# PSUM bank assignment and transpose order at the layer boundary, filler matmul counts, and engine choice for splitting the hidden state

A Trainium2 kernel in Tile, reviewed for correctness before it was run.

## The reference

~~~python
import jax, jax.numpy as jnp
from jax import lax
import numpy as np
D_MODEL = 1024
BATCH = 1
SEQ = 512
DEPTH = 2
RET_HEAD_DIM = 128
RET_WIDTH = D_MODEL // 2
RET_HEADS = RET_WIDTH // RET_HEAD_DIM
HGRN_HEAD_DIM = 128
HGRN_WIDTH = D_MODEL - RET_WIDTH
HGRN_HEADS = HGRN_WIDTH // HGRN_HEAD_DIM
MIX_WIDTH = RET_WIDTH + HGRN_WIDTH
IN_WIDTHS = [RET_WIDTH] * 4 + [HGRN_WIDTH] * 5
IN_COLS = sum(IN_WIDTHS)
RET_CHUNK = 128
HGRN_CHUNK = 64
ROPE_BASE = 10000.0
N_EXPERTS = 16
CAPACITY_FACTOR = 2
EXPERT_FF = 1024
NORM_EPS = 1e-6
kernel_name = "hymba_style_retention_hgrn2_expert_choice_encoder"
def rms_normalize(x):
    xf = x.astype(jnp.float32)
    return (xf * lax.rsqrt(jnp.mean(xf * xf, axis=-1, keepdims=True) + NORM_EPS)).astype(x.dtype)
def rms_norm(x, g):
    return rms_normalize(x) * g.astype(x.dtype)
def to_heads(t, n_heads):
    b, s, _ = t.shape
    return t.reshape(b, s, n_heads, -1).transpose(0, 2, 1, 3)
def from_heads(t):
    b, h, s, d = t.shape
    return t.transpose(0, 2, 1, 3).reshape(b, s, h * d)
def to_chunks(t, chunk):
    b, h, s, d = t.shape
    return t.reshape(b, h, s // chunk, chunk, d).transpose(2, 0, 1, 3, 4)
def from_chunks(t):
    n, b, h, c, d = t.shape
    return t.transpose(1, 2, 0, 3, 4).reshape(b, h, n * c, d)
def rotary(x, pos):
    half = x.shape[-1] // 2
    inv_freq = ROPE_BASE ** (-jnp.arange(half, dtype=jnp.float32) / half)
    ang = pos.astype(jnp.float32)[:, None] * inv_freq[None, :]
    cos = jnp.cos(ang).astype(x.dtype)
    sin = jnp.sin(ang).astype(x.dtype)
    x1, x2 = x[..., :half], x[..., half:]
    return jnp.concatenate([x1 * cos - x2 * sin, x1 * sin + x2 * cos], axis=-1)
def retention_scan(q, k, v, log_gamma, include_diag):
    b, h, s, dk = q.shape
    dv = v.shape[-1]
    dt = q.dtype
    L = RET_CHUNK
    t = jnp.arange(L, dtype=jnp.float32)
    diff = t[:, None] - t[None, :]
    mask = (diff >= 0) if include_diag else (diff > 0)
    lg = log_gamma[:, None, None]
    intra_decay = jnp.where(mask, jnp.exp(lg * jnp.maximum(diff, 0.0)), 0.0).astype(dt)
    q_decay = jnp.exp(log_gamma[:, None] * (t + 1.0))[:, :, None].astype(dt)
    k_decay = jnp.exp(log_gamma[:, None] * (L - 1.0 - t))[:, :, None].astype(dt)
    chunk_decay = jnp.exp(log_gamma * L)[:, None, None].astype(dt)
    def step(state, inp):
        qc, kc, vc = inp
        scores = jnp.einsum('bhid,bhjd->bhij', qc, kc) * intra_decay
        out = (jnp.einsum('bhij,bhjv->bhiv', scores, vc)
               + jnp.einsum('bhid,bhdv->bhiv', qc * q_decay, state))
        state = chunk_decay * state + jnp.einsum('bhjd,bhjv->bhdv', kc * k_decay, vc)
        return state, out
    state0 = jnp.zeros((b, h, dk, dv), dt)
    _, out = lax.scan(step, state0, (to_chunks(q, L), to_chunks(k, L), to_chunks(v, L)))
    return from_chunks(out)
def hgrn2_scan(q, k, v, log_f):
    b, h, s, dk = q.shape
    dv = v.shape[-1]
    dt = q.dtype
    L = HGRN_CHUNK
    causal = jnp.tril(jnp.ones((L, L), dtype=bool))[:, :, None]
    def step(state, inp):
        qc, kc, vc, gc = inp
        cum = jnp.cumsum(gc, axis=2)
        rel = jnp.exp(jnp.where(causal, cum[:, :, :, None, :] - cum[:, :, None, :, :], -jnp.inf)).astype(dt)
        scores = jnp.einsum('bhtd,bhsd,bhtsd->bhts', qc, kc, rel)
        out = (jnp.einsum('bhts,bhsv->bhtv', scores, vc)
               + jnp.einsum('bhtd,bhdv->bhtv', qc * jnp.exp(cum).astype(dt), state))
        cum_end = cum[:, :, -1, :]
        k_to_end = kc * jnp.exp(cum_end[:, :, None, :] - cum).astype(dt)
        state = (jnp.exp(cum_end).astype(dt)[..., None] * state
                 + jnp.einsum('bhsd,bhsv->bhdv', k_to_end, vc))
        return state, out
    state0 = jnp.zeros((b, h, dk, dv), dt)
    _, out = lax.scan(step, state0, (to_chunks(q, L), to_chunks(k, L), to_chunks(v, L), to_chunks(log_f, L)))
    return from_chunks(out)
def flip_seq(t):
    return jnp.flip(t, axis=2)
def hybrid_mixer(xn, w_in, ret_g, hgrn_g, w_out, lb):
    b, s, _ = xn.shape
    dt = xn.dtype
    proj = xn @ w_in
    splits = np.cumsum(IN_WIDTHS)[:-1].tolist()
    rq, rk, rv, rg, hq, hf_fwd, hf_bwd, hi, hg = jnp.split(proj, splits, axis=-1)
    pos = jnp.arange(s)
    q = rotary(to_heads(rq, RET_HEADS), pos)
    k = rotary(to_heads(rk, RET_HEADS), pos) * (RET_HEAD_DIM ** -0.5)
    v = to_heads(rv, RET_HEADS)
    log_gamma = jnp.log1p(-(2.0 ** (-5.0 - jnp.arange(RET_HEADS, dtype=jnp.float32))))
    r_out = (retention_scan(q, k, v, log_gamma, True)
             + flip_seq(retention_scan(flip_seq(q), flip_seq(k), flip_seq(v), log_gamma, False)))
    r_out = from_heads(rms_normalize(r_out)) * ret_g.astype(dt) * jax.nn.silu(rg)
    q2 = jax.nn.silu(to_heads(hq, HGRN_HEADS)) * (HGRN_HEAD_DIM ** -0.5)
    v2 = to_heads(hi, HGRN_HEADS)
    def forget(z):
        z = z.astype(jnp.float32)
        if lb is None:
            return jax.nn.log_sigmoid(z), jax.nn.sigmoid(-z).astype(dt)
        lbh = lb.astype(jnp.float32).reshape(HGRN_HEADS, 1, HGRN_HEAD_DIM)
        f = lbh + (1.0 - lbh) * jax.nn.sigmoid(z)
        return jnp.log(f), ((1.0 - lbh) * jax.nn.sigmoid(-z)).astype(dt)
    logf_f, k_f = forget(to_heads(hf_fwd, HGRN_HEADS))
    logf_b, k_b = forget(to_heads(hf_bwd, HGRN_HEADS))
    h_out = (hgrn2_scan(q2, k_f, v2, logf_f)
             + flip_seq(hgrn2_scan(flip_seq(q2), flip_seq(k_b), flip_seq(v2), flip_seq(logf_b))))
    h_out = rms_norm(from_heads(h_out), hgrn_g) * jax.nn.silu(hg)
    return jnp.concatenate([r_out, h_out], axis=-1) @ w_out
def expert_choice_ffn(xn, w_router, w_gate, w_up, w_down):
    b, s, d = xn.shape
    cap = CAPACITY_FACTOR * s // N_EXPERTS
    affinity = jax.nn.softmax((xn @ w_router).astype(jnp.float32), axis=-1)
    gate, idx = lax.top_k(jnp.swapaxes(affinity, 1, 2), cap)
    xe = jax.vmap(lambda xb, ib: xb[ib])(xn, idx)
    hid = (jax.nn.silu(jnp.einsum('becd,edf->becf', xe, w_gate))
           * jnp.einsum('becd,edf->becf', xe, w_up))
    ye = jnp.einsum('becf,efd->becd', hid, w_down) * gate[..., None].astype(xn.dtype)
    return jax.vmap(lambda yb, ib: jnp.zeros((s, d), yb.dtype).at[ib.reshape(-1)].add(yb.reshape(-1, d)))(ye, idx)
def setup_inputs(seed: int = 0) -> dict:
    key = jax.random.key(seed)
    ks = jax.random.split(key, 14)
    f32 = jnp.float32
    x = jax.random.normal(ks[0], (BATCH, SEQ, D_MODEL), f32)
    norm1_g = 1.0 + 0.02 * jax.random.normal(ks[1], (DEPTH, D_MODEL), f32)
    w_in = jax.random.normal(ks[2], (DEPTH, D_MODEL, IN_COLS), f32) * D_MODEL ** -0.5
    ret_norm_g = 1.0 + 0.02 * jax.random.normal(ks[3], (DEPTH, RET_WIDTH), f32)
    hgrn_norm_g = 1.0 + 0.02 * jax.random.normal(ks[4], (DEPTH, HGRN_WIDTH), f32)
    w_out = jax.random.normal(ks[5], (DEPTH, MIX_WIDTH, D_MODEL), f32) * MIX_WIDTH ** -0.5
    lower_bounds = 0.1 * jax.random.normal(ks[6], (DEPTH, HGRN_WIDTH), f32)
    norm2_g = 1.0 + 0.02 * jax.random.normal(ks[7], (DEPTH, D_MODEL), f32)
    w_router = jax.random.normal(ks[8], (DEPTH, D_MODEL, N_EXPERTS), f32) * D_MODEL ** -0.5
    w_gate = jax.random.normal(ks[9], (DEPTH, N_EXPERTS, D_MODEL, EXPERT_FF), f32) * D_MODEL ** -0.5
    w_up = jax.random.normal(ks[10], (DEPTH, N_EXPERTS, D_MODEL, EXPERT_FF), f32) * D_MODEL ** -0.5
    w_down = jax.random.normal(ks[11], (DEPTH, N_EXPERTS, EXPERT_FF, D_MODEL), f32) * EXPERT_FF ** -0.5
    final_norm_g = 1.0 + 0.02 * jax.random.normal(ks[12], (D_MODEL,), f32)
    return {"x": x, "norm1_g": norm1_g, "w_in": w_in, "ret_norm_g": ret_norm_g,
            "hgrn_norm_g": hgrn_norm_g, "w_out": w_out, "lower_bounds": lower_bounds,
            "norm2_g": norm2_g, "w_router": w_router, "w_gate": w_gate, "w_up": w_up,
            "w_down": w_down, "final_norm_g": final_norm_g}
def reference(x, norm1_g, w_in, ret_norm_g, hgrn_norm_g, w_out, lower_bounds,
              norm2_g, w_router, w_gate, w_up, w_down, final_norm_g):
    lbs = jax.nn.softmax(lower_bounds.astype(jnp.float32), axis=0)
    lbs = jnp.cumsum(lbs, axis=0) - lbs[0]
    h = x
    for layer in range(DEPTH):
        lb = lbs[layer] if layer > 0 else None
        h = h + hybrid_mixer(rms_norm(h, norm1_g[layer]), w_in[layer], ret_norm_g[layer],
                             hgrn_norm_g[layer], w_out[layer], lb)
        h = h + expert_choice_ffn(rms_norm(h, norm2_g[layer]), w_router[layer],
                                  w_gate[layer], w_up[layer], w_down[layer])
    return rms_norm(h, final_norm_g)
_drawn_inputs = setup_inputs
def setup_inputs(seed=0):
    import zlib
    import numpy as np
    out = dict(_drawn_inputs(seed))
    spreads = {}
    factors = {'ret_norm_g': 8.966,
     'hgrn_norm_g': 8.664,
     'lower_bounds': 7.022,
     'final_norm_g': 8.324,
     'norm2_g': 4.857}
    for name, (base, spread) in spreads.items():
        noise = np.random.default_rng([zlib.crc32(name.encode()), seed]).standard_normal(out[name].shape)
        drawn = base * np.exp(spread * noise) if base else spread * noise
        out[name] = __import__('jax').numpy.asarray(drawn.astype(out[name].dtype))
    for name, factor in factors.items():
        out[name] = (out[name] * factor).astype(out[name].dtype)
    return out
~~~

## The kernel before

This version passed the check below.

Parts that the change does not touch are left out, as marked.

~~~python
from collections import deque
from contextlib import ExitStack
import numpy as np
import concourse.bass as bass
import concourse.tile as tile
from concourse import mybir
F32 = mybir.dt.float32
F32R = mybir.dt.float32r
BF = mybir.dt.bfloat16
U8 = mybir.dt.uint8
AF = mybir.ActivationFunctionType
OP = mybir.AluOpType
P = 128
S = 512
D = 1024
NT = S // P
ND = D // P
NH = 4
DEPTH = 2
NE = 16
CAP = 64
EPS = 1e-6
LEVELS = (2, 4, 8, 16, 32, 64)
N_SLOTS = 22
PIECES = ((0, 512), (512, 256), (768, 256))
# ... lines 26 to 56 left out
class Kernel:
    def __init__(self, ctx, tc, a, out, depth=DEPTH, dump=None):
        self.tc, self.nc, self.a, self.out = tc, tc.nc, a, out
        self.depth, self.dump = depth, dump or {}
        pool = lambda name, bufs, **k: ctx.enter_context(tc.tile_pool(name=name, bufs=bufs, **k))
# ... lines 62 to 74 left out
    def slot(self, shape, dt=F32):
# ... lines 76 to 79 left out
        t = self.sp.tile([P] + list(shape), dt, tag=f"s{i}", name=f"s{i}_{self.n}")
# ... lines 81 to 86 left out
    def tmp2(self, dt=F32, shape=(512,)):
        self.n += 1
        return self.t2.tile([P] + list(shape), dt, tag="t2", name=f"t2_{self.n}")
    def tmp4(self, shape=(1024,), dt=F32):
        self.n += 1
        return self.t4.tile([P] + list(shape), dt, tag="t4", name=f"t4_{self.n}")
    def small(self, shape, dt=F32, tag=None, bufs=None):
        self.n += 1
        tag = tag or "sm" + "x".join(map(str, shape))
        return self.sm.tile([P] + list(shape), dt, tag=tag, name=f"sm_{self.n}", bufs=bufs)
    def pj(self):
        self.n += 1
        return self.ps.tile([P, 512], F32, tag="pj", name=f"pj_{self.n}", bufs=4)
    def pb(self):
        self.n += 1
        return self.ps.tile([P, 512], F32, tag="pb", name=f"pb_{self.n}", bufs=4)
# ... lines 103 to 139 left out
    def pump(self, until=None, ahead=99, kinds=None):
        while self.wq:
            if until is None:
                if not self.free or self.early() >= self.EARLY or kinds and self.wq[0][0][0] not in kinds or \
                        sum(1 for k in self.loaded if not kinds or k[0] in kinds) >= ahead:
                    return
            key = self.wq[0][0]
            self.load(*self.wq.popleft())
            if key == until:
                return
    def load(self, key, src, shape):
        t = self.slot(shape)
        for i, part in enumerate(src if isinstance(src, list) else [src]):
            dst = t[:, i] if isinstance(src, list) else t
            self.nc.sync.dma_start(dst if len(part.shape) > 2 or isinstance(src, list) else dst.rearrange("p k c -> p (k c)"), part)
        self.loaded[key] = t
    def early(self):
        return sum(1 for k in self.loaded if k[1] > self.layer)
    def take(self, key):
        if key not in self.loaded:
            self.pump(until=key)
        return self.loaded.pop(key)
    def consts(self):
        nc, a, cp = self.nc, self.a, self.cp
        self.rows = self.tmp2(shape=(P,))[:16]
        nc.sync.dma_start(self.rows, a["norm1_g"].rearrange("l (h p) -> (l h) p", p=P))
        self.ident = cp.tile([P, P], F32, name="ident")
        nc.sync.dma_start(self.ident, a["ident"])
        self.eps = cp.tile([P, 1], F32, name="eps")
        nc.vector.memset(self.eps, EPS)
        self.root()
        self.pick = cp.tile([P, 2, NH + 32], F32, name="pick")
# ... lines 172 to 174 left out
    def norm_gain(self):
        nc = self.nc
        pt = self.pb()
        nc.tensor.transpose(pt[:, :16], self.rows, self.ident[:16, :16])
        self.cols1 = self.cp.tile([P, 16], F32, name="cols1")
        nc.vector.tensor_copy(self.cols1, pt[:, :16])
# ... lines 181 to 186 left out
    def more_consts(self):
        nc, a, cp = self.nc, self.a, self.cp
        q = nc.gpsimd
        pt = self.pb()
        nc.tensor.transpose(pt[:, :24], self.rows, self.ident[:24, :24])
        for i in range(2):
            nc.tensor.transpose(pt[:, 24 + 8 * i:32 + 8 * i], self.rows2[:, self.apart(0, i)], self.ident[:8, :8])
        self.cols = cp.tile([P, 40], F32, name="cols")
        nc.vector.tensor_copy(self.cols[:, :24], pt[:, :24])
        nc.vector.tensor_copy(self.cols[:, 24:].rearrange("p (j two) -> p two j", two=2),
                              pt[:, 24:40].rearrange("p (two j) -> p two j", two=2))
        self.lmask = cp.tile([P, len(LEVELS), P], U8, name="lmask")
        lm = self.tmp4([len(LEVELS), P])
        q.dma_start(lm, a["lmask"])
        nc.gpsimd.tensor_copy(self.lmask, lm)
        for nm, shape in (("slots", [CAP]), ("sel", [NH + 1 + NT]), ("two", [P]), ("fold", [NE]), ("dec_k", [NH, 2])):
            t = cp.tile([P] + shape, F32, name=nm)
            setattr(self, nm, t)
            q.dma_start(t, a[nm])
        turns = self.tmp2(shape=(P + 2,))
        nc.gpsimd.memset(turns, 0.0)
        nc.gpsimd.memset(self.view(turns, 1, [[2, P // 2 + 1]]), 1.0)
        self.parity = cp.tile([P, P + 2], F32R, name="parity")
        nc.gpsimd.tensor_copy(self.parity, turns)
        self.selR = cp.tile([P, NH + 1], F32R, name="selR")
        nc.gpsimd.tensor_copy(self.selR, self.sel[:, :NH + 1])
        u = self.tmp2(shape=(P,))
        q.dma_start(u, a["upto"])
        self.upto, self.all = cp.tile([P, P], BF, name="upto"), cp.tile([P, P], BF, name="all")
        nc.gpsimd.tensor_copy(self.upto, u)
        nc.gpsimd.memset(self.all, 1.0)
        self.lower_bound()
    def lower_bound(self):
        nc, cp = self.nc, self.cp
        lb = cp.tile([P, 8, 4], F32, name="lbwork")
        l0, l1 = self.cols[:, 16:20], self.cols[:, 20:24]
        v = nc.vector
        v.tensor_tensor(lb[:, 0], l0, l1, op=OP.max)
        v.tensor_tensor(lb[:, 1], l0, lb[:, 0], op=OP.subtract)
        v.tensor_tensor(lb[:, 2], l1, lb[:, 0], op=OP.subtract)
        nc.scalar.activation(lb[:, 1:3], lb[:, 1:3], AF.Exp)
        v.tensor_tensor(lb[:, 3], lb[:, 1], lb[:, 2], op=OP.add)
# ... lines 229 to 231 left out
        v.tensor_tensor(lb[:, 5], lb[:, 1], lb[:, 2], op=OP.add)
        v.tensor_tensor(lb[:, 6], lb[:, 5], lb[:, 1], op=OP.subtract)
        v.tensor_scalar(lb[:, 7], lb[:, 6], -1.0, 1.0, op0=OP.mult, op1=OP.add)
        self.lb, self.omlb = lb[:, 6], lb[:, 7]
# ... lines 236 to 251 left out
    def root(self):
        self.nc.scalar.activation(self.small([1], tag="root", bufs=1), self.eps, AF.Sqrt)
    def idle(self, n):
        pt, x = self.pb(), self.picked[0][0].rearrange("p t c -> p (t c)")
        for _ in range(n):
            self.nc.tensor.matmul(pt, lhsT=x[:, :P], rhs=x[:, :512], start=True, stop=True)
# ... lines 258 to 261 left out
        return r
    def rstd_steps(self, a, b, out):
        nc, v = self.nc, self.nc.vector
        w = self.small([3, NT], tag="rstd")[:, :, a:b]
        v.scalar_tensor_tensor(w[:, 0], self.ss[:, 0, a:b], D * EPS, self.ss[:, 1, a:b], op0=OP.add, op1=OP.add)
        nc.scalar.activation(w[:, 1], w[:, 0], AF.Sqrt, scale=1.0 / D)
        yield
        v.reciprocal(w[:, 1], w[:, 1])
        v.tensor_tensor(w[:, 2], w[:, 1], w[:, 1], op=OP.mult)
        v.scalar_tensor_tensor(w[:, 2], w[:, 2], -0.5 / D, w[:, 0], op0=OP.mult, op1=OP.mult)
        v.scalar_tensor_tensor(out, w[:, 2], 1.5, w[:, 1], op0=OP.add, op1=OP.mult)
    def load_h(self, src):
        self.h = [self.slot([2, D]) for _ in range(2)]
        for tt in range(NT):
            self.nc.sync.dma_start(self.h[tt // 2][:, tt % 2], src[:, tt])
    def begin(self, l):
        self.mix_layer, self.nsplit, self.parts, self.wo = l, 0, {}, {}
        self.turned = {}
    def turn_in(self, ks, banks):
        for tt in range(NT):
            for k, pt in zip(ks, banks):
                self.nc.tensor.transpose(pt[:, tt * P:(tt + 1) * P], self.h[tt // 2][:, tt % 2, k * P:(k + 1) * P],
                                         self.ident)
        self.turned.update(zip(ks, banks))
    def gain1(self, k):
        return self.cols1[:, 8 * self.mix_layer + k:8 * self.mix_layer + k + 1]
    def evacuate_turned(self, k, x, engine):
        if engine is self.nc.scalar:
            engine.activation(x, self.turned[k], AF.Copy, scale=self.gain1(k))
        else:
            engine.tensor_scalar(x, self.turned[k], self.gain1(k), None, op0=OP.mult)
        self.turned[k] = (x,)
    def norm1(self, l):
        nc, v = self.nc, self.nc.vector
        if l == 0:
            self.begin(0)
            self.new_squares()
            self.norm_gain()
            banks = [self.pj() for _ in range(4)] + [self.pb() for _ in range(4)]
            self.turn_in(range(ND), banks)
            for tt in range(NT):
                self.squares(tt, 0, 0, 512, nc.scalar)
                self.squares(tt, 1, 512, 512, v)
        r = self.rstd(0, NT)
        if l > 0:
            self.evacuate_turned(6, self.xg[:, 2], v)
            for t in self.h:
                nc.gpsimd.dma_start(self.hd[:, 2 * self.h.index(t):2 * self.h.index(t) + 2], t)
        self.put(*self.h)
        if l > 0:
            self.split(0)
        self.evacuate_turned(0, self.tmp2(), nc.scalar)
        if l == 0:
            self.split(0)
        pr = self.pj()
        for tt in range(NT):
            nc.tensor.matmul(pr[:, tt * P:(tt + 1) * P], lhsT=r[:, tt:tt + 1].to_broadcast([P, P]), rhs=self.ident,
                             start=True, stop=True)
        rb = self.tmp2()
# ... lines 321 to 323 left out
        for k in range(ND):
            H, L = self.xH[k // 4][:, k % 4], self.xL[k // 4][:, k % 4]
# ... lines 326 to 334 left out
            if k == 0:
                nc.scalar.activation(rb, pr, AF.Copy)
                v.tensor_tensor(L, x, H, op=OP.subtract)
                if l > 0:
                    self.evacuate_turned(7, self.xg[:, 3], v)
                continue
            if late:
                v.tensor_tensor(*late, op=OP.subtract)
                late = None
            if k % 2:
                nc.gpsimd.tensor_tensor(L, x, H, op=OP.subtract)
            else:
                late = L, x, H
# ... lines 348 to 351 left out
    WAITS, RATE = (1, 1, 2), 0.7
    EARLY = 5
    COSTS = (1.2, 1.3, 0.65, 1.9)
    BUDGET = (1.0, 1.2, 1.0, 0.9, 2.2, 1.3)
    GROUPS = (4, 5, 6, 7, 0, 1, 2, 3, 8)
    def split(self, upto):
        nc = self.nc
        while self.nsplit <= min(upto, 4 * len(self.GROUPS) - 1):
            i = self.nsplit
            self.nsplit += 1
# ... lines 362 to 367 left out
            nc.scalar.activation(wh, src, AF.Copy)
            e = nc.gpsimd if self.GROUPS[i // 4] in (7, 2) and i % 2 or i == 0 else nc.vector
            e.tensor_tensor(low, src, wh, op=OP.subtract)
            self.parts[i] = part
            if jj:
                self.put(self.raw)
    def proj(self, n, natural, evacuate):
        nc = self.nc
        pg = [self.pj() for _ in range(4)]
        for q in range(4):
            self.split(4 * n + q + 1)
            part = self.parts.pop(4 * n + q)
            wh, low = part[:, 0], part[:, 1]
            order = [(c, k2) for k2 in range(2) for c in range(4)] if n == 0 and q < 3 else \
                [(c, k2) for c in range(4) for k2 in range(2)]
            for i, (c, k2) in enumerate(order):
                cs = slice(c * P, (c + 1) * P)
                k = 2 * q + k2
                H, L = wh[:, k2], low[:, k2]
# ... lines 387 to 399 left out
    def forget(self, l, d, c, ps):
        nc = self.nc
        F, K = self.F[c // 2][:, c % 2, d], self.K[c // 2][:, c % 2, d]
# ... lines 403 to 427 left out
    def rotate(self, name, c, ps):
# ... lines 429 to 435 left out
        nc.vector.tensor_tensor(dst, ps, self.rope[:, 0], op=OP.mult)
        nc.gpsimd.tensor_tensor(sw, sw, self.rope[:, 1], op=OP.mult)
        self.add_late(dst, sw)
    def add_late(self, *sums):
# ... lines 440 to 449 left out
    def hgrn_pair(self, hp):
        nc, v = self.nc, self.nc.vector
        heads = (2 * hp, 2 * hp + 1)
        F, K = self.F[hp], self.K[hp]
        Q = self.slot([2, 2, S])
        AT, T, Tn, kt, B = {}, {}, {}, {}, {}
        def ascend(c, n, m):
            q0, k0, J = Q[:, c % 2], K[:, c % 2], S // (2 * m)
            t, ts = T[c]
            to = t.offset
            kv = self.view(k0, m, [[S - m, 2], [2 * m, J], [1, m]])
            tk = bass.AP(tensor=t.tensor, offset=to, ap=[list(t.ap[0]), [ts + 1, 2], [2, J], [0, m]])
            v.tensor_tensor(kv, kv, tk, op=OP.mult)
            if 2 * m < P:
# ... lines 464 to 481 left out
        X = {}
# ... lines 483 to 515 left out
        W = {}
# ... lines 517 to 598 left out
    def retention(self):
# ... lines 600 to 605 left out
        W, X, AT = {}, {}, {}
# ... lines 607 to 617 left out
        def states(c):
            g = float((1.0 - 2.0 ** (-5.0 - c)) ** P)
            self.states(W[c], self.rv, c, lambda d, b: g)
            q = self.rq[:, c].rearrange("p (b t) -> p b t", b=NT)
            for d in range(2):
                nc.gpsimd.tensor_tensor(W[c][d], q[:, d:d + 3], dec_q[:, c, 1 - d, None].to_broadcast([P, 3, P]),
                                        op=OP.mult)
        def out(c):
# ... lines 626 to 631 left out
        for c in range(NH):
            sq = self.hsq if c == 0 else self.tmp2()
            nc.gpsimd.tensor_tensor(sq, self.oh[:, c], self.oh[:, c], op=OP.mult)
            if c > 0:
                nc.gpsimd.tensor_tensor(self.hsq, self.hsq, sq, op=OP.add)
        for c in range(NH + 1):
            if c < NH:
# ... lines 639 to 647 left out
    def mixed(self, k, x):
        for H, L, i in zip(self.mH, self.mL, (0, 2 * P)):
            yield H[:, k], L[:, k], x[:, i:i + 2 * P]
    def norms(self):
# ... lines 652 to 654 left out
        for c in range(NH):
# ... lines 656 to 658 left out
            for H, L, x in self.mixed(c, o):
                nc.scalar.activation(H, x, AF.Copy)
                nc.gpsimd.tensor_tensor(L, x, H, op=OP.subtract)
            yield 1.3
        self.put(self.ro, self.rg)
# ... lines 664 to 667 left out
    def mix_out(self, row, c, ps):
# ... lines 669 to 674 left out
        for i in (c - 1, c) if c == NH - 1 else (c - 1,):
            if i >= 0:
                for H, L, x in self.mixed(NH + i, self.oh[:, i]):
                    nc.scalar.activation(H, x, AF.Copy)
                    nc.vector.tensor_tensor(L, x, H, op=OP.subtract)
    def wout_split(self, l):
        nc = self.nc
        for f in range(2):
            for j in range(2):
                raw = self.take(("out", l, f, j))
                wh, low = self.slot([4, 512], F32R), self.slot([4, 512], F32R)
                for i in range(2):
                    part = slice(2 * i, 2 * i + 2)
                    nc.scalar.activation(wh[:, part], raw[:, part], AF.Copy)
                    (nc.vector if i or f > j else nc.gpsimd).tensor_tensor(low[:, part], raw[:, part], wh[:, part], op=OP.subtract)
                    yield 0.6
                self.put(raw)
                self.wo[f, j] = (wh, low)
    def lead(self, gen, side=None, budget=0.0):
        credit = 0.0
        for _ in gen:
            self.pump(ahead=2, kinds=("in", "out"))
            credit += budget
            while side is not None and credit > 0.0:
                cost = next(side, None)
                if cost is None:
                    break
                credit -= cost
    def mixer(self, l):
# ... lines 704 to 707 left out
        if l == 0:
            self.const_rows()
        self.lead(self.proj(0, False, self.silu_q))
        if l == 0:
            self.more_consts()
        self.F = [self.slot([2, 2, S]) for _ in range(2)]
        self.K = [self.slot([2, 2, S]) for _ in range(2)]
        for n, d in ((1, 1), (2, 0)):
            self.lead(self.proj(n, False, lambda c, ps: self.forget(l, d, c, ps)))
        self.oh = None
        self.hsq = self.t2.tile([P, S], F32, name=f"hsq{l}", tag="tn", bufs=1)
        hg = self.hgrn()
        B = self.BUDGET
        self.lead(self.proj(3, True, lambda c, ps: self.copy_out("v2", c, ps)), hg, B[0])
        self.left = ()
        for n, nm in ((4, "rq"), (5, "rk")):
            self.lead(self.proj(n, False, lambda c, ps: self.rotate(nm, c, ps)), hg, B[n - 3])
        self.add_late()
        self.lead(self.proj(6, True, lambda c, ps: self.copy_out("rv", c, ps)), hg, B[3])
        wo = self.wout_split(l)
        def eighth():
# ... lines 729 to 732 left out
        side = eighth()
        self.lead(self.proj(7, False, lambda c, ps: self.gate_out("rg", 4 * l, c, ps)), side, B[4])
        for _ in side:
            pass
# ... lines 737 to 739 left out
        side = ninth()
        self.lead(self.proj(8, False, lambda c, ps: self.mix_out(8 + 4 * l, c, ps)), side, B[5])
        for _ in side:
            pass
# ... lines 744 to 748 left out
    def output(self, l):
# ... lines 750 to 754 left out
        self.aff = self.t2.tile([P, S], F32, tag="tn", name=f"rows{l}", bufs=1)[:NE]
# ... lines 756 to 770 left out
        for tt, f in [(tt, f) for tt in range(NT) for f in range(2)]:
            ts, fs = slice(tt % 2 * P, (tt % 2 + 1) * P), slice(f * 512, (f + 1) * 512)
            po = self.pj()
            for k in range(ND):
                H, L = (w[:, k % 4] for w in self.wo[f, k // 4])
                xh, xl = (m[tt // 2][:, k, ts] for m in (mH, mL))
                for i, (x, w) in enumerate(((xh, H), (xh, L), (xl, H))):
                    nc.tensor.matmul(po, lhsT=x, rhs=w, start=(k == 0 and i == 0), stop=(k == ND - 1 and i == 2))
                if k > 0:
                    credit = step(credit + (self.RATE if k < 7 else 0))
                if tt == NT - 1 and k % 4 == 3:
                    self.put(*self.wo[f, k // 4])
                    self.pump()
            if f and tt % 2:
                self.put(mH[tt // 2], mL[tt // 2])
                self.pump()
            hv = self.h[tt // 2][:, tt % 2, fs]
            nc.vector.tensor_tensor(hv, hv, po, op=OP.add)
            self.squares(tt, f, f * 512, 512, nc.scalar)
            if tt == NT - 1 and f == 0:
                self.parted(0)
            if tt == NT - 1 and f:
                self.idle(8)
            work.append(self.turn(tt, f))
            if f:
                work.append(self.affinity(tt))
        while work or self.later:
            step(0.6)
    def turn(self, tt, f):
        nc = self.nc
        if tt not in self.hT:
            self.hT[tt] = self.tmp4([ND, P])
        pt = self.pb()
        for k in range(4):
            nc.tensor.transpose(pt[:, k * P:(k + 1) * P],
                                self.h[tt // 2][:, tt % 2, self.apart(4 * f * P, k)], self.ident)
        nc.scalar.activation(self.hT[tt][:, 4 * f:4 * f + 4], pt.rearrange("p (k t) -> p k t", k=4), AF.Copy)
        yield
    def router_weights(self, l):
        nc = self.nc
        self.g2 = self.cols[:, 24 + 8 * l:32 + 8 * l]
        raw = self.tmp2(shape=(ND, NE))
        nc.gpsimd.dma_start(raw.rearrange("p (j k) e -> p j (k e)", k=2),
                            self.a["w_router"][l].rearrange("(j p k) e -> p j (k e)", p=P, k=2))
        self.wr = self.small([ND, 32], tag="wr", bufs=1)
        nc.gpsimd.memset(self.wr, 0.0)
        nc.gpsimd.tensor_tensor(self.wr[:, :, :NE], raw, self.g2[:, :, None].to_broadcast([P, ND, NE]), op=OP.mult)
    def affinity(self, tt):
        nc, v = self.nc, self.nc.vector
        r = self.ra[:, tt, 0:1]
        last = tt == NT - 1
        for _ in self.rstd_steps(tt, tt + 1, r):
            if last:
                nc.scalar.activation(self.small([1], tag="root", bufs=1), self.eps, AF.Exp)
                self.search()
            for _ in range(0 if last else self.WAITS[0]):
                yield
        pt = self.pb()[:, :P]
        for k in range(ND):
            g = k % 4
            nc.tensor.matmul(pt[32 * g:32 * g + 32], lhsT=self.wr[:, k], rhs=self.hT[tt][:, k], start=(k < 4), stop=(k >= 4))
        lt = self.tmp2(shape=(P,))
        if last:
            v.tensor_copy(lt, pt)
        else:
            nc.scalar.activation(lt, pt, AF.Copy)
        if tt < NT - 1:
            yield
        pl = self.pb()[:, :NE]
        nc.tensor.matmul(pl, lhsT=lt, rhs=self.fold, start=True, stop=True)
        if last:
            self.idle(6)
            self.search()
        mx = self.small([2], tag="mx")
        v.tensor_reduce(mx[:, 0:1], pl, axis=mybir.AxisListType.X, op=OP.max)
        v.tensor_scalar(mx[:, 0:1], mx[:, 0:1], r, -1.0, op0=OP.mult, op1=OP.mult)
        a = self.affN[:, tt]
        nc.scalar.activation(a, pl, AF.Exp, scale=r, bias=mx[:, 0:1], accum_out=mx[:, 1:2])
        if last:
            self.search()
        else:
            self.root()
            for _ in range(self.WAITS[1]):
                yield
        v.reciprocal(mx[:, 1:2], mx[:, 1:2])
        v.tensor_scalar(a, a, mx[:, 1:2], None, op0=OP.mult)
        if last:
            self.search()
        for _ in range(0 if last else self.WAITS[2]):
            yield
        pt = self.pb()[:NE, :P]
        nc.tensor.transpose(pt, a, self.ident)
        if last:
            self.idle(16)
        best = self.best
        if tt == 2:
            nc.scalar.activation(best[0][:, CAP:], pt, AF.Copy)
        if tt == 3:
            self.later.append(self.largest(best[0][:, :CAP], pt))
            yield
        nc.scalar.activation(self.aff[:, tt * P:(tt + 1) * P], pt, AF.Copy)
        if tt == 1:
            self.later.append(self.largest(best[0][:, :CAP], self.aff[:, :2 * P]))
        elif tt == 2:
            self.later.append(self.largest(best[1], best[0]))
    def search(self):
        return next(self.later[0], None) if self.later else None
    def largest(self, dst, src):
        v = self.nc.vector
        w = self.tmp2()[:NE, :src.shape[1]]
        for i in range(CAP // 8):
            m8 = dst[:, 8 * i:8 * i + 8]
# ... lines 883 to 887 left out
    def select(self, l):
        nc, v = self.nc, self.nc.vector
        best = self.best
        a, b = best[1], best[0][:, :CAP]
        last = self.small([1], tag="last", bufs=1)[:NE]
        v.tensor_tensor(a, a, self.view(b, CAP - 1, [[-1, CAP]]), op=OP.max)
        v.tensor_reduce(last, a, axis=mybir.AxisListType.X, op=OP.min)
        pt = self.pb()[:, :NE]
        nc.tensor.transpose(pt, last.to_broadcast([NE, P]), self.ident[:NE, :NE])
        G = self.small([2, NT, NE], BF, tag="G", bufs=1)
        edge = pt[:, None, :].to_broadcast([P, NT, NE])
        v.tensor_tensor(G[:, 0], self.affN, edge, op=OP.is_gt)
        v.tensor_tensor(G[:, 1], self.affN, edge, op=OP.is_equal)
        pc = self.pb()[:, :2 * NT * NE].rearrange("p (a t e) -> p a t e", a=2, t=NT)
        mm = lambda o, w, x, start=False, stop=False: nc.tensor.matmul(o, lhsT=w, rhs=x, start=start, stop=stop)
        mm(pc, self.upto, G, start=True)
        for t in range(NT - 1):
            mm(pc[:, :, t + 1:], self.all, G[:, :, t, None].to_broadcast([P, 2, NT - 1 - t, NE]))
        for t in range(NT):
            mm(pc[:, 1], self.all, G[:, 0, t, None].to_broadcast([P, NT, NE]), stop=(t == NT - 1))
        self.idle(4)
        pos = self.small([2, NT, NE], tag="posN", bufs=1)
        v.tensor_tensor(pos, G, pc, op=OP.mult)
        self.posN = pos[:, 0]
        v.scalar_tensor_tensor(self.posN, pos[:, 0], -1.0, pos[:, 1], op0=OP.add, op1=OP.add)
    def parted(self, u):
        H, L = (self.tmp4([NT, 2 * P], dt=F32R) for _ in range(2))
        for i, h in enumerate(self.h):
            x, ts = h[:, :, u * 2 * P:(u + 1) * 2 * P], slice(2 * i, 2 * i + 2)
            self.nc.scalar.activation(H[:, ts], x, AF.Copy)
            self.nc.vector.tensor_tensor(L[:, ts], x, H[:, ts], op=OP.subtract)
        self.picked[u] = H, L
    def gather(self, g):
        nc, v = self.nc, self.nc.vector
        oh = self.tmp4([NT, 2 * P], dt=F32R)
        self.oh[g] = oh
        for tt in range(NT):
            v.tensor_tensor(oh[:, tt].rearrange("p (e c) -> p e c", c=CAP), self.slots[:, None, :].to_broadcast([P, 4, CAP]),
                            self.posN[:, tt, 4 * g:4 * g + 4, None].to_broadcast([P, 4, CAP]), op=OP.is_equal)
        yield
        if g > 0:
            for u in range(2):
                self.parted(u)
                yield
            self.put(self.xe)
            self.xe = self.slot([ND, 2 * P])
        xe = self.xe
        for u in range(4):
            for ks in ((0,), (1,)) if u == g == 0 else ((2 * u, 2 * u + 1),):
                pt = self.pb()[:, :len(ks) * 2 * P].rearrange("p (k c) -> p k c", c=2 * P)
                for i, k in enumerate(ks):
                    for tt in range(NT):
                        for x in self.picked[u]:
                            nc.tensor.matmul(pt[:, i], lhsT=x[:, tt, k % 2::2], rhs=oh[:, tt], start=(tt == 0 and x is self.picked[u][0]),
                                             stop=(tt == NT - 1 and x is self.picked[u][1]))
                for i, k in enumerate(ks):
                    nc.scalar.activation(xe[:, k], pt[:, i], AF.Copy, scale=self.g2[:, k:k + 1])
                if k == 1 and g == 0:
# ... lines 946 to 949 left out
    def factors(self, q):
        nc = self.nc
        pg = self.pb()[:, :2]
        oh = self.oh[q // 2].bitcast(F32)
        for e in range(2):
# ... lines 955 to 962 left out
    def where(self, q):
        nc = self.nc
        pt = self.pb()
        oh = self.oh[q // 2].bitcast(F32)
        for tt in range(NT):
            nc.tensor.transpose(pt[:, tt * P:(tt + 1) * P], oh[:, tt, q % 2 * P:q % 2 * P + P], self.ident)
        ohT = self.tmp2(F32R)
        nc.scalar.activation(ohT, pt, AF.Copy)
        return ohT
    def expert_pair(self, l, q, gather, before):
        nc, v = self.nc, self.nc.vector
        final = q == NE // 2 - 1
        at = q % 2 * P
        pg = [self.pj() for _ in range(4)]
        for j in range(4):
            apart = q == j == 0
            for i in range(4 if apart else 2):
                n = i % 2
                nm = ("w_gate", "w_up")[n]
                if apart:
                    W = [self.take((nm, l, -1, i // 2))]
                    ks = [(i // 2, [W[0][:, e] for e in range(2)])]
                else:
                    W = [self.take((nm, l, 2 * q + e, j)) for e in range(2)]
                    ks = [(2 * j + k2, [w[:, k2] for w in W]) for k2 in range(2)]
                for k, w in ks:
                    for f in range(2):
                        for e in range(2):
# ... lines 991 to 1022 left out
        for f in range(2):
            pt = self.pb()
            for k in range(4):
                cols = slice((4 * f + k) * P, (4 * f + k + 1) * P) if final else self.apart(4 * f * P, k)
                nc.tensor.transpose(pt[:, k * P:(k + 1) * P], hid[:, cols], self.ident)
            nc.scalar.activation(hT[:, 4 * f:4 * f + 4], pt.rearrange("p (k c) -> p k c", k=4), AF.Copy)
        yH, yL = [], []
        def weigh(lo, n, py):
# ... lines 1031 to 1034 left out
            nc.scalar.activation(yH[0][:, cs], py, AF.Copy, scale=gate)
            v.scalar_tensor_tensor(yL[0][:, cs], py, gate, yH[0][:, cs], op0=OP.mult, op1=OP.subtract)
        def spread(tt, lo, n):
            cs = slice(lo, lo + n)
            pc = self.pb()[:, :n]
            for y in yH[0], yL[0]:
                nc.tensor.matmul(pc, lhsT=ohT[:, tt * P:(tt + 1) * P], rhs=y[:, cs], start=(y is yH[0]), stop=(y is yL[0]))
            dst = (self.h if q >= NE // 2 - 2 else self.acc)[tt // 2][:, tt % 2, cs]
            if q == 0:
                nc.scalar.activation(dst, pc, AF.Copy)
            else:
                v.tensor_tensor(dst, dst, pc, op=OP.add)
        def rest():
            for tt in range(NT):
# ... lines 1049 to 1051 left out
        if final:
            last = l == self.depth - 1
            if last:
                self.final_gain()
            else:
# ... lines 1057 to 1060 left out
            for i, (lo, n) in enumerate(PIECES):
                py = self.pb()[:, :n]
                m = 1024 // n
                for j in range(ND // m):
                    W = self.take(("w_down", l, i, j))
                    for k2 in range(m):
                        k = m * j + k2
                        for e in range(2):
                            nc.tensor.matmul(py[e * CAP:(e + 1) * CAP], lhsT=hT[:, k, e * CAP:(e + 1) * CAP],
                                             rhs=W[:, e, k2], start=(k == 0), stop=(k == ND - 1))
                    self.put(W)
                    self.pump()
                    if i > 0 and j == 0:
                        for tt in range(NT):
                            spread(tt, *PIECES[i - 1])
                            self.squares(tt, i - 1, *PIECES[i - 1], nc.scalar)
                            if last and i == 1:
                                nc.gpsimd.tensor_tensor(self.ys[tt // 2][:, tt % 2, :PIECES[0][1]], self.h[tt // 2][:, tt % 2, :PIECES[0][1]],
                                                        self.gf[:, :PIECES[0][1]], op=OP.mult)
                weigh(lo, n, py)
            v.tensor_tensor(self.ss[:, 0], self.ss[:, 0], self.ss[:, 1], op=OP.add)
            if not last:
                self.turn_pieces(1)
            pc = [self.pb()[:, :n] for _ in range(NT)]
            for y in yH[0], yL[0]:
                for tt in range(NT):
                    nc.tensor.matmul(pc[tt], lhsT=ohT[:, tt * P:(tt + 1) * P], rhs=y[:, lo:], start=(y is yH[0]), stop=(y is yL[0]))
            for tt in range(NT):
                dst = self.h[tt // 2][:, tt % 2, lo:]
                v.tensor_tensor(dst, dst, pc[tt], op=OP.add)
                self.squares(tt, 1, lo, n, nc.scalar if tt < NT - 1 else v)
            if not last:
                self.turn_pieces(0)
                self.turn_pieces(2)
            return iter(())
        py = [self.pb() for _ in range(2)]
        for j in range(4):
            W = [self.take(("w_down", l, 2 * q + e, j)) for e in range(2)]
            for k2 in range(2):
                k = 2 * j + k2
                for f in range(2):
                    for e in range(2):
                        nc.tensor.matmul(py[f][e * CAP:(e + 1) * CAP], lhsT=hT[:, k, e * CAP:(e + 1) * CAP],
                                         rhs=W[e][:, k2, f * 512:(f + 1) * 512], start=(k == 0), stop=(k == ND - 1))
            self.put(*W)
            self.pump()
        if q == NE // 2 - 2:
            for tt in range(NT):
                hv = self.h[tt // 2][:, tt % 2]
                nc.gpsimd.tensor_tensor(hv, hv, self.acc[tt // 2][:, tt % 2], op=OP.add)
            self.put(*self.acc)
            self.pump()
        for f in range(2):
            weigh(f * 512, 512, py[f])
        return rest()
    def turn_pieces(self, i):
        lo, n = PIECES[i]
        ks = range(lo // P, (lo + n) // P)
        self.turn_in(ks, [(self.pj if i else self.pb)() for k in ks])
        if i == 1:
            for k in ks:
                self.evacuate_turned(k, self.xg[:, k % 4], self.nc.scalar)
    def ffn(self, l):
        self.select(l)
        self.oh = {}
        self.first = self.gather(0)
        for _ in range(3):
            next(self.first)
        rest = iter(())
        n = NE // 2
        for q in range(n):
            rest = self.expert_pair(l, q, self.gather(q // 2 + 1) if q % 2 and q + 1 < n else iter(()), rest)
    def final_gain(self):
        self.gf = self.slot([2, D])[:, 0]
        row = self.a["final_norm_g"]
        self.nc.gpsimd.dma_start(self.gf, bass.AP(tensor=row.tensor, offset=row.offset, ap=[[0, P], [1, D]]))
        self.ys = [self.slot([2, D]) for _ in range(2)]
    def final(self):
# ... lines 1139 to 1149 left out
    def body(self):
        self.plan()
        self.xv = self.a["x"].rearrange("b (t p) d -> p (b t) d", p=P)
        self.hd = self.dp.tile([S, D], F32, name="hd").rearrange("(t p) d -> p t d", p=P)
# ... lines 1154 to 1156 left out
        for l in range(self.depth):
            self.layer = l
            self.mixer(l)
            if "mix" in self.dump and l == self.depth - 1:
                self.final_gain()
                for tt in range(NT):
                    nc = self.nc
                    nc.gpsimd.tensor_tensor(self.ys[tt // 2][:, tt % 2, :512], self.h[tt // 2][:, tt % 2, :512],
                                            self.gf[:, :512], op=OP.mult)
                break
            self.ffn(l)
        self.final()
_INS = ["x", "norm1_g", "w_in", "ret_norm_g", "hgrn_norm_g", "w_out", "lower_bounds", "norm2_g", "w_router",
# ... lines 1170 to 1175 left out
def kernel(**inputs):
    import concourse.bacc as bacc
    from concourse.bass_utils import run_bass_kernel_spmd
    nc = bacc.Bacc("TRN2", target_bir_lowering=False, num_devices=1, dynamic_dma_scratch_size=4096)
    host = {n: np.ascontiguousarray(inputs[n]) for n in _INS}
    host.update(shape_constants())
    arrays, aps = {}, {}
    for n, v in host.items():
        arrays[f"in_{n}_dram"] = v
        aps[n] = nc.dram_tensor(f"in_{n}_dram", v.shape, mybir.dt.from_np(v.dtype), kind="ExternalInput").ap()
    out = nc.dram_tensor("out_0_dram", (1, S, D), F32, kind="ExternalOutput").ap()
# ... lines 1187 to 1191 left out
~~~

## The change

The change shortens the tail of the last expert pair in a layer. The last output piece accumulates in `pj` banks, so the transposes of the finished first piece can fill the four `pb` banks, one whole bank at a time, before the last adds are issued. The number of filler matmuls that keep the tensor engine busy around routing is trimmed. The low-part subtraction of `parted(0)` moves from the vector engine to GpSimd to take load off the vector engine.

~~~diff
--- before.py
+++ after.py
@@ -276,13 +276,13 @@
             self.nc.sync.dma_start(self.h[tt // 2][:, tt % 2], src[:, tt])
     def begin(self, l):
         self.mix_layer, self.nsplit, self.parts, self.wo = l, 0, {}, {}
         self.turned = {}
-    def turn_in(self, ks, banks):
-        for tt in range(NT):
-            for k, pt in zip(ks, banks):
-                self.nc.tensor.transpose(pt[:, tt * P:(tt + 1) * P], self.h[tt // 2][:, tt % 2, k * P:(k + 1) * P],
-                                         self.ident)
+    def turn_in(self, ks, banks, by_bank=False):
+        order = [(tt, i) for tt in range(NT) for i in range(len(ks))]
+        for tt, i in sorted(order, key=lambda x: x[1]) if by_bank else order:
+            self.nc.tensor.transpose(banks[i][:, tt * P:(tt + 1) * P],
+                                     self.h[tt // 2][:, tt % 2, ks[i] * P:(ks[i] + 1) * P], self.ident)
         self.turned.update(zip(ks, banks))
     def gain1(self, k):
         return self.cols1[:, 8 * self.mix_layer + k:8 * self.mix_layer + k + 1]
     def evacuate_turned(self, k, x, engine):
@@ -789,9 +789,9 @@
             self.squares(tt, f, f * 512, 512, nc.scalar)
             if tt == NT - 1 and f == 0:
                 self.parted(0)
             if tt == NT - 1 and f:
-                self.idle(8)
+                self.idle(4)
             work.append(self.turn(tt, f))
             if f:
                 work.append(self.affinity(tt))
         while work or self.later:
@@ -838,9 +838,9 @@
             yield
         pl = self.pb()[:, :NE]
         nc.tensor.matmul(pl, lhsT=lt, rhs=self.fold, start=True, stop=True)
         if last:
-            self.idle(6)
+            self.idle(4)
             self.search()
         mx = self.small([2], tag="mx")
         v.tensor_reduce(mx[:, 0:1], pl, axis=mybir.AxisListType.X, op=OP.max)
         v.tensor_scalar(mx[:, 0:1], mx[:, 0:1], r, -1.0, op0=OP.mult, op1=OP.mult)
@@ -860,9 +860,9 @@
             yield
         pt = self.pb()[:NE, :P]
         nc.tensor.transpose(pt, a, self.ident)
         if last:
-            self.idle(16)
+            self.idle(15)
         best = self.best
         if tt == 2:
             nc.scalar.activation(best[0][:, CAP:], pt, AF.Copy)
         if tt == 3:
@@ -904,9 +904,9 @@
         for t in range(NT - 1):
             mm(pc[:, :, t + 1:], self.all, G[:, :, t, None].to_broadcast([P, 2, NT - 1 - t, NE]))
         for t in range(NT):
             mm(pc[:, 1], self.all, G[:, 0, t, None].to_broadcast([P, NT, NE]), stop=(t == NT - 1))
-        self.idle(4)
+        self.idle(2)
         pos = self.small([2, NT, NE], tag="posN", bufs=1)
         v.tensor_tensor(pos, G, pc, op=OP.mult)
         self.posN = pos[:, 0]
         v.scalar_tensor_tensor(self.posN, pos[:, 0], -1.0, pos[:, 1], op0=OP.add, op1=OP.add)
@@ -914,9 +914,9 @@
         H, L = (self.tmp4([NT, 2 * P], dt=F32R) for _ in range(2))
         for i, h in enumerate(self.h):
             x, ts = h[:, :, u * 2 * P:(u + 1) * 2 * P], slice(2 * i, 2 * i + 2)
             self.nc.scalar.activation(H[:, ts], x, AF.Copy)
-            self.nc.vector.tensor_tensor(L[:, ts], x, H[:, ts], op=OP.subtract)
+            (self.nc.vector if u else self.nc.gpsimd).tensor_tensor(L[:, ts], x, H[:, ts], op=OP.subtract)
         self.picked[u] = H, L
     def gather(self, g):
         nc, v = self.nc, self.nc.vector
         oh = self.tmp4([NT, 2 * P], dt=F32R)
@@ -1080,18 +1080,19 @@
                 weigh(lo, n, py)
             v.tensor_tensor(self.ss[:, 0], self.ss[:, 0], self.ss[:, 1], op=OP.add)
             if not last:
                 self.turn_pieces(1)
-            pc = [self.pb()[:, :n] for _ in range(NT)]
+            pc = [self.pj()[:, :n] for _ in range(NT)]
             for y in yH[0], yL[0]:
                 for tt in range(NT):
                     nc.tensor.matmul(pc[tt], lhsT=ohT[:, tt * P:(tt + 1) * P], rhs=y[:, lo:], start=(y is yH[0]), stop=(y is yL[0]))
+            if not last:
+                self.turn_pieces(0)
             for tt in range(NT):
                 dst = self.h[tt // 2][:, tt % 2, lo:]
                 v.tensor_tensor(dst, dst, pc[tt], op=OP.add)
                 self.squares(tt, 1, lo, n, nc.scalar if tt < NT - 1 else v)
             if not last:
-                self.turn_pieces(0)
                 self.turn_pieces(2)
             return iter(())
         py = [self.pb() for _ in range(2)]
         for j in range(4):
@@ -1115,9 +1116,9 @@
         return rest()
     def turn_pieces(self, i):
         lo, n = PIECES[i]
         ks = range(lo // P, (lo + n) // P)
-        self.turn_in(ks, [(self.pj if i else self.pb)() for k in ks])
+        self.turn_in(ks, [(self.pj if i == 2 else self.pb)() for k in ks], by_bank=i == 0)
         if i == 1:
             for k in ks:
                 self.evacuate_turned(k, self.xg[:, k % 4], self.nc.scalar)
     def ffn(self, l):
~~~

## The check

The check is the build for the chip, then a run in the instruction-level simulator with its race detector on. The run must end, and the outputs must be finite and agree with the reference within bounds. The ways it can end:

A. it passes
B. a data race: two accesses to the same memory (SBUF, PSUM or DRAM) that nothing orders, a PSUM bank conflict among them
C. a semaphore race: a wait that different increments can meet, or an increment or clear that is not ordered with a wait and can change what the wait sees
D. deadlock or hang: instructions wait on each other for ever, whether the build finds the cycle, the simulator stops, or the run times out
E. NaN or inf turns up in an output or on the way
F. wrong values: finite, but they differ from the reference by more than the check allows
G. a read of memory that was never written or still holds another tile's data, or an access out of bounds
H. the build refuses the kernel: no space, an operand or instruction that the hardware rules do not allow, or a check of the builder such as low-precision accumulation
I. the chip stops the program with an error

## The review, before the run

**Bank rotation at the end of the final expert pair (highest risk).** `pj` and `pb` have four banks each, so all eight PSUM banks are spoken for. The new order for layer 0 can be walked in code order.

- `pb` before the tail: the `py` banks are last read by `weigh`, and each `spread` bank by its add. All of these precede `turn_pieces(1)` in the code.
- `turn_pieces(1)` takes two `pb` banks for k = 4, 5. `evacuate_turned(k, self.xg[:, k % 4], self.nc.scalar)` reads them inside the same call and replaces `turned[k]` with the SBUF copy. Nothing reads the banks later.
- `pc = [self.pj()[:, :n] ...]` takes four `pj` banks. The earlier holders are the gate/up tiles `pg`, consumed into `hid` before `hT` is built. All four are free.
- `turn_pieces(0)` takes four `pb` banks. Two can start at once, and the others wait at most for `weigh` or the two scalar evacuations. Neither of those needs another `pb` bank.
- The adds release `pc`. `turn_pieces(2)` then takes two `pj` banks.
- In `norm1`, `turned[0..3]` sit in `pb` and `turned[6], turned[7]` in `pj`, exactly as before. `pr = self.pj()` finds a spare bank.

Every allocation is satisfied by releases whose last access comes earlier in the code, so no slot cycle forms.

`squares` now runs while `turn_pieces(0)` holds all of `pb`, and its body is not shown. In layer 0, `norm1` already calls it after `turn_in(range(ND), banks)` has filled all eight banks. That makes a PSUM scratch tile inside it very unlikely.

**Data order of the moved transposes.** `turn_pieces(0)` reads columns 0–511 of `h`. Those are finished by `spread(tt, *PIECES[0])` at `i == 1, j == 0`. Columns 512–767 are finished at `i == 2, j == 0`. The adds that now follow touch only `lo:` = 768 onward. Even whole-tile tracking would only make the adds wait for the transposes, which do not depend on the adds. `turn_pieces(2)` reads 768–1023 and still follows the adds.

**`turn_in` rewrite.** `order` has 4 × len(ks) pairs and the sort on `x[1]` is stable. The `by_bank` path therefore visits bank 0 for tt 0..3, then bank 1, and so on. Every 128-column block of each bank is written once, so no unwritten PSUM is read. The default path keeps the old order. `ks` is a range and can be indexed; `norm1` passes `range(ND)`. The transposes write disjoint columns and nothing accumulates in these banks, so clearing the bank's written-bits is harmless (the Trainium skill, "PSUM — Partial Sum Buffer").

**Accumulation in `pc`.** There are four groups in four banks, each with `start` on `yH[0]` and `stop` on `yL[0]`. Only the tag changed.

**`parted(0)` on GpSimd.** The operands are `h`, `H` and `L`, all in SBUF, so the rule that GpSimd cannot reach PSUM is respected. An F32R result from a GpSimd subtract already occurs in `wout_split` and `norms`. The shape is [128, 2, 256] with a row step of 1024, a legal pattern. The `t4` tiles keep their order of first write: H, then L. Tile supplies the cross-engine waits to the gather matmuls.

**Filler matmuls.** `idle` writes a fresh `pb` bank that nobody reads, from `self.picked[0][0]`. `parted(0)` creates that tile at `f == 0`, before the first call. Counts of 4, 4, 15 and 2 are all positive and allocate the same number of tiles as before.

**Numerics.** Operand values and summation order do not change. The router reads `hT`, not `picked`, so expert selection is unaffected.

**Last layer.** `turn_pieces` is skipped; only `pc` moves to `pj`, which is free by then.

The place that deserves the least trust is the run from `turn_pieces(1)` to `turn_pieces(2)`, because all eight banks are in use there.

Chances: A 93%, B 1%, C 0.5%, D 3%, E 0.5%, F 0.5%, G 0.5%, H 1%, I 0%.

Forecast: A

## The result

The version passed the check. It also gave the right result on a Trainium2 chip.

## An earlier try

An earlier version of this change deadlocked:

~~~text
DeadlockException: Deadlock detected!
Tile t4_389_2821 (needed by I-2823, InstTensorTensor from kernel.py::920) is waiting for a slot of tag 't4' of pool 't4' (bufs=6); all of that tag's slots are held by t4_333_2493, t4_334_2494, t4_383_2789, t4_386_2814, t4_387_2815, t4_388_2820.
Tile s4_404_2918 (needed by I-2919, InstDMACopy from kernel.py::154) is waiting for a slot of tag 's4' of pool 'slots' (bufs=1); all of that tag's slots are held by s4_297_2255.
If the tiles on a line above must be live at the same time, raise bufs= for their tag or give some of them another tag.
  line 1189, in kernel: with tile.TileContext(nc) as tc:
~~~

From that version to this one:

~~~diff
--- before.py
+++ after.py
@@ -771,30 +771,30 @@
         for tt, f in [(tt, f) for tt in range(NT) for f in range(2)]:
             ts, fs = slice(tt % 2 * P, (tt % 2 + 1) * P), slice(f * 512, (f + 1) * 512)
             po = self.pj()
             for k in range(ND):
                 H, L = (w[:, k % 4] for w in self.wo[f, k // 4])
                 xh, xl = (m[tt // 2][:, k, ts] for m in (mH, mL))
                 for i, (x, w) in enumerate(((xh, H), (xh, L), (xl, H))):
                     nc.tensor.matmul(po, lhsT=x, rhs=w, start=(k == 0 and i == 0), stop=(k == ND - 1 and i == 2))
                 if k > 0:
-                    credit = step(credit + (self.RATE if k < (6 if tt == NT - 1 and f else 7) else 0))
+                    credit = step(credit + (self.RATE if k < 7 else 0))
                 if tt == NT - 1 and k % 4 == 3:
                     self.put(*self.wo[f, k // 4])
                     self.pump()
             if f and tt % 2:
                 self.put(mH[tt // 2], mL[tt // 2])
                 self.pump()
             hv = self.h[tt // 2][:, tt % 2, fs]
             nc.vector.tensor_tensor(hv, hv, po, op=OP.add)
             self.squares(tt, f, f * 512, 512, nc.scalar)
-            if tt >= NT // 2 and f == 0:
-                self.parted(0, (tt - NT // 2,))
+            if tt == NT - 1 and f == 0:
+                self.parted(0)
             if tt == NT - 1 and f:
                 self.idle(4)
             work.append(self.turn(tt, f))
             if f:
                 work.append(self.affinity(tt))
         while work or self.later:
             step(0.6)
     def turn(self, tt, f):
         nc = self.nc
@@ -904,26 +904,25 @@
         for t in range(NT - 1):
             mm(pc[:, :, t + 1:], self.all, G[:, :, t, None].to_broadcast([P, 2, NT - 1 - t, NE]))
         for t in range(NT):
             mm(pc[:, 1], self.all, G[:, 0, t, None].to_broadcast([P, NT, NE]), stop=(t == NT - 1))
         self.idle(2)
         pos = self.small([2, NT, NE], tag="posN", bufs=1)
         v.tensor_tensor(pos, G, pc, op=OP.mult)
         self.posN = pos[:, 0]
         v.scalar_tensor_tensor(self.posN, pos[:, 0], -1.0, pos[:, 1], op0=OP.add, op1=OP.add)
-    def parted(self, u, tiles=(0, 1)):
-        if u not in self.picked:
-            self.picked[u] = [self.tmp4([NT, 2 * P], dt=F32R) for _ in range(2)]
-        H, L = self.picked[u]
-        for i in tiles:
-            x, ts = self.h[i][:, :, u * 2 * P:(u + 1) * 2 * P], slice(2 * i, 2 * i + 2)
+    def parted(self, u):
+        H, L = (self.tmp4([NT, 2 * P], dt=F32R) for _ in range(2))
+        for i, h in enumerate(self.h):
+            x, ts = h[:, :, u * 2 * P:(u + 1) * 2 * P], slice(2 * i, 2 * i + 2)
             self.nc.scalar.activation(H[:, ts], x, AF.Copy)
-            self.nc.vector.tensor_tensor(L[:, ts], x, H[:, ts], op=OP.subtract)
+            (self.nc.vector if u else self.nc.gpsimd).tensor_tensor(L[:, ts], x, H[:, ts], op=OP.subtract)
+        self.picked[u] = H, L
     def gather(self, g):
         nc, v = self.nc, self.nc.vector
         oh = self.tmp4([NT, 2 * P], dt=F32R)
         self.oh[g] = oh
         for tt in range(NT):
             v.tensor_tensor(oh[:, tt].rearrange("p (e c) -> p e c", c=CAP), self.slots[:, None, :].to_broadcast([P, 4, CAP]),
                             self.posN[:, tt, 4 * g:4 * g + 4, None].to_broadcast([P, 4, CAP]), op=OP.is_equal)
         yield
         if g > 0:
@@ -1076,19 +1075,19 @@
                             spread(tt, *PIECES[i - 1])
                             self.squares(tt, i - 1, *PIECES[i - 1], nc.scalar)
                             if last and i == 1:
                                 nc.gpsimd.tensor_tensor(self.ys[tt // 2][:, tt % 2, :PIECES[0][1]], self.h[tt // 2][:, tt % 2, :PIECES[0][1]],
                                                         self.gf[:, :PIECES[0][1]], op=OP.mult)
                 weigh(lo, n, py)
             v.tensor_tensor(self.ss[:, 0], self.ss[:, 0], self.ss[:, 1], op=OP.add)
             if not last:
                 self.turn_pieces(1)
-            pc = [self.pb()[:, :n] for _ in range(NT)]
+            pc = [self.pj()[:, :n] for _ in range(NT)]
             for y in yH[0], yL[0]:
                 for tt in range(NT):
                     nc.tensor.matmul(pc[tt], lhsT=ohT[:, tt * P:(tt + 1) * P], rhs=y[:, lo:], start=(y is yH[0]), stop=(y is yL[0]))
             if not last:
                 self.turn_pieces(0)
             for tt in range(NT):
                 dst = self.h[tt // 2][:, tt % 2, lo:]
                 v.tensor_tensor(dst, dst, pc[tt], op=OP.add)
                 self.squares(tt, 1, lo, n, nc.scalar if tt < NT - 1 else v)
@@ -1112,19 +1111,19 @@
                 nc.gpsimd.tensor_tensor(hv, hv, self.acc[tt // 2][:, tt % 2], op=OP.add)
             self.put(*self.acc)
             self.pump()
         for f in range(2):
             weigh(f * 512, 512, py[f])
         return rest()
     def turn_pieces(self, i):
         lo, n = PIECES[i]
         ks = range(lo // P, (lo + n) // P)
-        self.turn_in(ks, [(self.pb if i == 2 else self.pj)() for k in ks], by_bank=i == 0)
+        self.turn_in(ks, [(self.pj if i == 2 else self.pb)() for k in ks], by_bank=i == 0)
         if i == 1:
             for k in ks:
                 self.evacuate_turned(k, self.xg[:, k % 4], self.nc.scalar)
     def ffn(self, l):
         self.select(l)
         self.oh = {}
         self.first = self.gather(0)
         for _ in range(3):
             next(self.first)
~~~

## Which parts matter

Each of these was run through the same check:

- the change without its part at lines 793 to 842 (from `self.idle(8)`) of the kernel before: passed the check
- the change without its part at lines 864 to 908 (from `self.idle(16)`) of the kernel before: passed the check

## Why

**t4 slots around `parted`.** The earlier try shows this was the tight place. Its exception says every slot of `t4` (bufs=6) was held while `t4_389_2821` waited. Counting from the hunk header at 904, line 920 of that version is the low-part subtract in `parted`. The pair came from `[self.tmp4([NT, 2 * P], dt=F32R) for _ in range(2)]`, and `tmp4` raises `self.n` by one, so 388 and 389 are one H, L pair.

The numbers fit `gather(0)`: 383 is `oh`, 384 and 385 are the two single-k banks under `u == g == 0`, and 386/387 and 388/389 are two pairs. 333/334 would then be the pair made in `output`. The calls that make the later pairs are left out, so this is a reading, not a proof.

With `if u not in self.picked`, an existing pair is written again when `gather(1)` calls `self.parted(u)`. In code order the waiter, the first write of 389, comes in `gather(0)`. 333/334 are accessed again in `gather(1)` (and in the later gathers too, if nothing resets `self.picked`), there in matmuls that also need `oh[1]`. That is another `t4` tile, first written after 389, so neither side can move.

The version that passed allocates a fresh pair on every call and stores it with `self.picked[u] = H, L`. In the code shown each old pair then ends at the matmuls of its own gather, which is the behaviour of the kernel before. Only the engine of the subtract differs for `u == 0`. All three operands are in SBUF, and Tile supplies the waits. Whether a reset of `self.picked` exists in left-out lines is not shown.

**PSUM banks at the layer boundary.** `pc` takes four `pj` banks, whose `pg` holders are consumed earlier in the code. `turn_pieces(1)` takes two `pb` banks and evacuates them inside the call. `turn_pieces(0)` takes four `pb` banks whose earlier readers also come first. The adds free `pc` before `turn_pieces(2)` asks for two `pj` banks.

The earlier try had the tags the other way round: pieces 0 and 1 in `pj`, `pc` and piece 2 in `pb`. There too the four banks of piece 0 and the four of `pc` carry different tags. The exception names no PSUM tile, and no run tests that choice alone.

**Data order.** `turn_pieces(0)` reads columns 0 to 511 of `h`, and the adds now behind it write from `lo` = 768. Moving `turn_pieces(2)` ahead of the adds as well would ask for `pj` banks while `pc` holds all four until those adds, and the adds would have to wait for the transposes that read the same columns: a cycle over slots. With free banks from elsewhere the transposes would read columns that still lack the last piece, and the values would be wrong (neither was run).

**Accumulation in `pc`.** The four groups are open together because `y` is the outer loop. Each has its own bank. Packing two 256-column groups into one bank would let the second `start` clear the first group's written-bits, and its `yL[0]` matmul would overwrite instead of add (the Trainium skill, "PSUM — Partial Sum Buffer"; not run here).

**Filler matmuls.** Each `idle` call takes one `pb` tile and overwrites it with `start=True, stop=True`, so the count cannot change a value. The two runs with these parts left out passed as well.

No run isolates the `turn_in` rewrite, the move to GpSimd or the bank reassignment. They are shown to pass only together.

## On a chip

A simulator pass alone would leave the chip's behaviour open, but this version also gave the right result on a Trainium2 chip, as the result states. Nothing shown says whether the filler counts or the GpSimd subtract gained time; the skill page on SBUF says GpSimd shares a port pair with the vector engine, so that gain is not assured.

## The review in hindsight

The forecast was right. The deciding step was the bank walk ending in "Every allocation is satisfied by releases whose last access comes earlier in the code, so no slot cycle forms", together with the column ranges that separate `turn_pieces(0)` from the later adds.

The review has one real thinness. It gave the `t4` tiles one line, "keep their order of first write: H, then L", and placed the least trust in the PSUM banks. The exception of the earlier try names tiles of `t4` and `slots`, none in PSUM. Order of first write is only half of the slot argument; the other half is where each pair is last accessed. The visible `self.picked[u] = H, L` and the fresh `tmp4` calls in `parted` would have supplied it: each call abandons the old pair, as in the kernel before. The pool's depth stands in left-out lines, so the slots themselves could not be counted.

## What to carry to other kernels

When a helper changes from allocating fresh tiles to reusing stored ones, find the new last access of each stored tile and compare it with the first write of every later tile of that tag. The earlier try filled all six `t4` slots that way, on the reading given above. When groups or transposes move to another PSUM tag, walk the tag's slots in code order and check that each release stands before the request that needs it. When transposes move ahead of adds, check the column ranges, because Tile keeps the code's order between accesses to the same data, right or wrong.
